# A change to a kernel

A Trainium2 kernel in raw Bass. Each change is traced through the code before it is run; then its result is given, and at the end why.

## The inputs

From the reference program:

~~~python
D_MODEL = 1024
BATCH = 1
SEQ = 2048
DEPTH = 1
DEC_BATCH = 8
DEC_SEQ = 16
PAST_LEN = 128
CHUNK = 64
D_CONV = 512
CONV_WIDTH = 31
D_SG = 512
SG_HEADS = 4
SG_HEAD_DIM = D_SG // SG_HEADS
SG_CHUNK = 128
D_MIX = D_CONV + D_SG
N_MEM = 256
X_HEADS = 4
X_HEAD_DIM = D_MODEL // X_HEADS
N_GROUPS = 4
EXPERTS_PER_GROUP = 8
N_EXPERTS = N_GROUPS * EXPERTS_PER_GROUP
TOP_K = 2
D_EXPERT = 512
MOE_BLOCK = 128
EPS = 1e-6
kernel_name = "hybrid_conv_sgmlp_memxattn_hmoe_stream_step"
~~~

The reference program's inputs, by name, type and shape:

~~~text
x_prompt: float32 [1, 2048, 1024]
x_sample: float32 [8, 16, 1024]
mem_prompt: float32 [1, 256, 1024]
state_conv: float32 [1, 8, 30, 512]
cache_mem_k: float32 [1, 8, 256, 4, 256]
cache_mem_v: float32 [1, 8, 256, 4, 256]
g_mix: float32 [1, 1024]
w_in: float32 [1, 1024, 2048]
conv_w: float32 [1, 31, 512]
conv_b: float32 [1, 512]
ln_conv_g: float32 [1, 512]
ln_conv_b: float32 [1, 512]
ln_v_g: float32 [1, 512]
ln_v_b: float32 [1, 512]
w_sg: float32 [1, 4, 128, 128]
b_sg: float32 [1, 4, 128]
w_out: float32 [1, 1024, 1024]
g_mem: float32 [1, 1024]
w_mk: float32 [1, 1024, 1024]
w_mv: float32 [1, 1024, 1024]
g_xattn: float32 [1, 1024]
w_xq: float32 [1, 1024, 1024]
w_xo: float32 [1, 1024, 1024]
g_ffn: float32 [1, 1024]
w_router_group: float32 [1, 1024, 4]
b_router_group: float32 [1, 4]
w_router_expert: float32 [1, 4, 1024, 8]
b_router_expert: float32 [1, 4, 8]
w_expert_gate: float32 [1, 32, 1024, 512]
w_expert_up: float32 [1, 32, 1024, 512]
w_expert_down: float32 [1, 32, 512, 1024]
g_final: float32 [1024]
~~~

## The kernel

This version passes the check below. Parts that the changes do not touch are left out, as marked.

~~~python
from contextlib import ExitStack, contextmanager
import numpy as np
import concourse.bass as bass
from concourse import mybir
F32 = mybir.dt.float32
I32 = mybir.dt.int32
U32 = mybir.dt.uint32
ALU = mybir.AluOpType
ACT = mybir.ActivationFunctionType
X = mybir.AxisListType.X
P = 128
D = 1024
KD = D // P
NT = 17
PT = 16
# ... lines 16 to 18 left out
TAPS = 31
# ... lines 20 to 23 left out
NG, EPG, NE = 4, 8, 32
DE = 512
KE = DE // P
TOK = NT * P
PAIRS = 2 * TOK
CAP = TOK
LANES = 2
HALF = P // LANES
EPL = NE // LANES
REG = CAP + P
EARLY = 11
STEPS_MIN = PAIRS // P
LAST = 4
QUAD = 32
QUADS = P // QUAD
# ... lines 39 to 41 left out
EXPERT_COLS = 3 * 4096
# ... lines 43 to 48 left out
        self.v, self.half, self.par = v, half, par
    def at(self, k):
        par = (self.par + k) % 2
        return Tile(self.v + k, self.half + (self.par + k - par) // 2, par)
    def exists(self, n=NT):
        return not isinstance(self.v, int) or 0 <= self.v < n
def fixed(v):
    return Tile(v, v // 2, v % 2)
def need(eng, sem, value):
    if isinstance(value, int) and value <= 0:
        return
    eng.wait_ge(sem, value)
# ... lines 61 to 69 left out
def build(nc, I, O):
# ... lines 71 to 86 left out
    with top:
        def alloc(stack):
            def sb(name, shape, dt=F32):
                return stack.enter_context(nc.sbuf_tensor(name, shape, dt))
# ... lines 91 to 98 left out
        sb, _, sem = alloc(top)
# ... lines 100 to 102 left out
        h3_d = nc.dram_tensor("h3_scratch", [TOK + P, D], F32, kind="Internal").ap()
        table_d = nc.dram_tensor("table_scratch", [NE * REG, 3], F32, kind="Internal").ap()
        ident = sb("ident", [P, P])
# ... lines 106 to 126 left out
        def settle(eng):
            eng.sem_inc(settled[eng], 1)
# ... lines 129 to 163 left out
        def turn_split(dve, dst, src):
            return dve.transpose(dst.rearrange("p k (b r) -> p b k r", r=QUAD), src.rearrange("p (b a k) -> p b k a", b=QUADS, a=QUAD))
        def row(dram, t):
            return dram[bass.ds(t.v, 1), :, :].rearrange("a p d -> (a p) d")
        with one_stage() as st:
# ... lines 169 to 211 left out
            pst = pb("a_pst", [P, 4, P])
# ... lines 213 to 229 left out
            with nc.Block() as block:
# ... lines 231 to 519 left out
                def _(dve):
                    def conv(pair_half, first, taps):
                        base = pair_half * (4 * TAPS) + first * TAPS
# ... lines 523 to 539 left out
                    def conv_sample():
                        base = (PT // 2) * 4 * TAPS
# ... lines 542 to 660 left out
                def _(pe):
                    def turn_x(t, half):
                        pe.wait_ge(S["normed"], t.v + 1)
                        need(pe, S["hT_done"], 2 * t.v + half)
                        for j in range(4):
                            k = 4 * half + j
                            last = pe.transpose(pst[:, j, :], xn[:, P * k:P * k + P], ident[:])
                        last.then_inc(S["turned"], 1)
# ... lines 669 to 852 left out
        with one_stage() as st:
# ... lines 854 to 860 left out
            pst = [pb(f"q_pst{i}", [P, 8, P]) for i in range(2)]
# ... lines 862 to 993 left out
        with one_stage() as st:
# ... lines 995 to 1013 left out
            with nc.Block() as block:
# ... lines 1015 to 1060 left out
                def _(dve):
                    dve.wait_ge(S["zeroed"], 1)
                    spread(dve.tensor_copy, qT[:], 1, "q_only")
                    for i in range(SEQS):
                        dve.wait_ge(S["kb_psum"], i + 1)
                        if i >= 4:
                            dve.wait_ge(S["s_psum"], 1)
                        dve.tensor_copy(KTs[i % 4][:, :, P:2 * P], psb[:]).then_inc(S["kb_done"], 1)
                    dve.wait_ge(S["s_psum"], 2)
                    dve.tensor_reduce(mx[:], pss[:], X, ALU.max).then_inc(S["max_done"], 1)
                    dve.wait_ge(S["max_done"], 1)
                    dve.tensor_scalar(nb[:], mx[:], -SCALE, None, ALU.mult).then_inc(S["nb_done"], 1)
                    dve.wait_ge(x1n_here[1], 16 * QUADS)
                    turn_split(dve, h2T[1][:], x1n[1][:]).then_inc(S["h2T_done"], 1)
# ... lines 1075 to 1077 left out
                    dve.tensor_tensor(prob[:], prob[:], rc[:].unsqueeze(2).to_broadcast([P, HEADS, NMEM]), ALU.mult).then_inc(S["prob_done"], 1)
                    dve.wait_ge(S["pT_psum"], 1)
                    spread(dve.tensor_copy, psa[:], 1, "pT_done")
# ... lines 1081 to 1083 left out
                def _(pe):
# ... lines 1085 to 1094 left out
                    def scores(u):
# ... lines 1096 to 1103 left out
                        last.then_inc(S["s_psum"], 1)
# ... lines 1105 to 1127 left out
                    pe.wait_ge(S["pT_done"], 4)
# ... lines 1129 to 1131 left out
                    for c in range(8):
                        last = pe.transpose(psb[:, c, :], o_tok[:, P * c:P * c + P], ident[:])
                    last.then_inc(S["oT_psum"], 1)
        def load_part(eng, e, base, n, r):
            name, k, here = (("w_expert_gate", KD, gate_here), ("w_expert_up", KD, up_here), ("w_expert_down", KE, down_here))[n]
            need(eng, here, 16 * r)
            if not isinstance(r, int):
# ... lines 1139 to 1145 stand in the diff
            x2 = [sb(f"r_x2{i}", [P, D]) for i in range(2)]
            h3 = [sb(f"r_h3{i}", [P, D]) for i in range(2)]
            h3T = sb("r_h3T", [P, KD, P])
            gf = sb("r_gffn", [P, D])
# ... lines 1150 to 1192 left out
            pst = pb("r_pst", [P, KD, P])
# ... lines 1194 to 1198 left out
            NS = STEPS_MAX + 2 * GROUP
# ... lines 1200 to 1214 left out
            at_place = sb("p_at_place", [NE, NE])
            steps_row = sb("p_steps_row", [1, 4, NS], I32)
            loads_row = sb("p_loads_row", [1, 3, NE], I32)
# ... lines 1218 to 1226 stand in the diff
            sg = x1r[1][:, 0:DE]
            hb = x1r[1][:, DE:2 * DE]
            hT = x1r[0][:, 0:KE * P].rearrange("p (k n) -> p k n", k=KE)
# ... lines 1230 to 1247 left out
            names = ("consts iotas squares1 eps1 rstd1 h2T_done s_psum max_done nb_done exp_done rc_done prob_done "
                     "p_turned pT_done o_psum x2_done squares eps rstd h3_done turned h3T_done r_psum lg_done gmax gidx gif gexp "
                     "goh lsel le8 v8 i8 i2f ef oh picked gexp2 den gate1 gate2 rank_psum rk rank slotf slot total_done ngm "
                     "nv1 pads rank2 sooner lists pad_psum pad_size padded").split()
            S = {n: sem("r_" + n) for n in names}
            x1n_here = [sem(f"r_x1n_here{i}") for i in range(2)]
            x1r_here = [sem(f"r_x1r_here{i}") for i in range(2)]
            x2_out = [sem(f"r_x2_out{i}") for i in range(2)]
# ... lines 1256 to 1262 stand in the diff
            xr_here = [sem(f"f_xr_here{i}") for i in range(2)]
            out_out = [sem(f"f_out_out{i}") for i in range(2)]
            pair_here = [sem(f"e_pair_here{i}") for i in range(2)]
            spair_here = [sem(f"e_spair_here{i}") for i in range(2)]
            x_here = [sem(f"e_x_here{i}") for i in range(2)]
# ... lines 1268 to 1285 left out
            with nc.Block() as block:
                @block.sync
                def _(sp):
# ... lines 1289 to 1297 left out
                    def store_h3(i):
                        sp.wait_ge(S["h3_done"], i + 1)
                        sp.dma_start(h3_d[P * i + P:P * i + 2 * P, :], h3[i % 2][:]).then_inc(h3_out[i % 2], 16)
# ... lines 1301 to 1303 left out
                    for s in range(NT + 1):
# ... lines 1305 to 1314 left out
                        if s == NT - 1:
                            sp.wait_ge(S["s_psum"], NT - 1)
# ... lines 1317 to 1325 left out
                    sp.dma_start(gl[:], I["g_final"].rearrange("(a d) -> a d", a=1).partition_broadcast(P).rearrange("p a d -> p (a d)")).then_inc(F["gl_here"], 16)
                    sp.wait_ge(T["loads_known"], 1)
                    with sp.Fori(0, NE - 3) as g:
# ... lines 1329 to 1331 left out
                        base = sp.value_load(loads_row[0:1, 2, bass.ds(r, 1)], min_val=0, max_val=2 * EXPERT_COLS)
                        sp.wait_ge(T["gate_done"], free)
                        settle(sp)
                        load_part(sp, e, base, 0, r)
                        sp.wait_ge(T["up_done"], free)
                        settle(sp)
                        load_part(sp, e, base, 1, r)
                        sp.wait_ge(T["down_done"], free)
                        settle(sp)
                        load_part(sp, e, base, 2, r)
                    pairs = count_pairs(sp)
                    for i in range(2):
                        sp.wait_ge(y_out[i], 16 * (pairs + 2 - i))
# ... lines 1345 to 1350 left out
                    for here in (gate_here, up_here, down_here):
                        sp.wait_ge(here, 16 * NE)
                @block.gpsimd
                def _(pool):
                    pool.iota(iota4[:], [[1, NG]], base=0, channel_multiplier=0, allow_small_or_imprecise_dtypes=True).then_inc(S["iotas"], 1)
                    pool.iota(iota32[:], [[1, NE]], base=0, channel_multiplier=0, allow_small_or_imprecise_dtypes=True).then_inc(S["iotas"], 1)
                    pool.affine_select(out=lower[:], in_=ones[:], compare_op=ALU.is_gt, fill=0.0, base=0,
                                       pattern=[[1, P]], channel_multiplier=-1).then_inc(S["iotas"], 1)
                    pool.iota(tokens_f[:], [[P, NT], [0, 2]], base=P, channel_multiplier=1, allow_small_or_imprecise_dtypes=True).then_inc(S["iotas"], 1)
                    pool.iota(bidx[:], [[0, 1]], base=0, channel_multiplier=1, allow_small_or_imprecise_dtypes=True).then_inc(S["lists"], 1)
                    for lane in range(LANES):
                        pool.iota(first_row[:, lane:lane + 1], [[0, 1]], base=EPL * REG * lane, channel_multiplier=HALF, allow_small_or_imprecise_dtypes=True).then_inc(S["lists"], 1)
                        pool.memset(last_row[:, lane:lane + 1], float(EPL * REG * (lane + 1) - HALF)).then_inc(S["lists"], 1)
                    pool.memset(zero[:], 0.0).then_inc(S["lists"], 1)
                    pool.iota(prio[:, 0:2], [[HALF + 1, 2]], base=HALF - P, channel_multiplier=0, allow_small_or_imprecise_dtypes=True).then_inc(S["lists"], 1)
                    pool.iota(prio[:, 2:EPL], [[1, EPL - 2]], base=4 * HALF - P + 2, channel_multiplier=0, allow_small_or_imprecise_dtypes=True).then_inc(S["lists"], 1)
                    pool.memset(prio[:, EPL:EPL + 1], float(EPL - P)).then_inc(S["lists"], 1)
                    pool.iota(prio[:, EPL + 1:NE], [[1, EPL - 1]], base=3 * HALF - P + EPL + 1, channel_multiplier=0, allow_small_or_imprecise_dtypes=True).then_inc(S["lists"], 1)
                    pool.memset(load[:, 1, 0:1], 1.0).then_inc(S["lists"], 1)
                    pool.iota(load[:, 2, :], [[1, NE]], base=0, channel_multiplier=0, allow_small_or_imprecise_dtypes=True).then_inc(S["lists"], 1)
                    pool.iota(load[:, 3, 0:EPL], [[0, EPL // 2], [EXPERT_COLS, 2]], base=EXPERT_COLS, channel_multiplier=0, allow_small_or_imprecise_dtypes=True).then_inc(S["lists"], 1)
                    pool.memset(load[:, 3, EPL:NE], 0.0).then_inc(S["lists"], 1)
                    pool.iota(slot_base[:], [[0, EPL // 2], [EXPERT_COLS, 2]], base=EXPERT_COLS, channel_multiplier=0).then_inc(S["lists"], 1)
                    pool.iota(place_f[:, 0, :], [[0, 2]], base=PT * P, channel_multiplier=1, allow_small_or_imprecise_dtypes=True).then_inc(S["iotas"], 1)
                    pool.iota(place_f[:, 1:NT, :], [[P, PT], [0, 2]], base=0, channel_multiplier=1, allow_small_or_imprecise_dtypes=True).then_inc(S["iotas"], 1)
                    def rms1(i):
# ... lines 1377 to 1379 left out
                        pool.tensor_scalar(rs1[:, 0:1], ss1[:], EPS, SCALE ** -2, ALU.add, ALU.mult).then_inc(S["eps1"], 1)
# ... lines 1381 to 1389 left out
                    def scatter_slots(i):
                        pool.wait_ge(S["slot"], i + 1)
                        for k in range(2):
                            settle(pool)
                            pool.indirect_dma_start(out=table_d, out_offset=bass.IndirectOffsetOnAxis(ap=slot_i[i % 2][:, k:k + 1], axis=0),
                                                    in_=val[i % 2][:, k, :], in_offset=None).then_inc(scattered[i % 2], 16)
                    def fetch_pairs(t, dst, here):
# ... lines 1397 to 1417 stand in the diff
                        settle(pool)
                        pool.indirect_dma_start(out=yb[t.par][:], out_offset=None, in_=x2_d.rearrange("t p d -> (t p) d"),
                                                in_offset=bass.IndirectOffsetOnAxis(ap=stoken[t.par][:], axis=0)).then_inc(xr_here[t.par], 16)
                    def scatter_x(t):
                        pool.wait_ge(F["added"], 2 * t.v + 2)
                        settle(pool)
                        pool.indirect_dma_start(out=x2_d.rearrange("t p d -> (t p) d"),
                                                out_offset=bass.IndirectOffsetOnAxis(ap=stoken[t.par][:], axis=0),
                                                in_=yb[t.par][:], in_offset=None).then_inc(y_out[t.par], 16)
# ... lines 1427 to 1430 left out
                    def scatter_out(t):
                        pool.wait_ge(F["scaled"], t.v + 1)
                        pool.wait_ge(F["oidx"], t.v + 1)
                        settle(pool)
                        pool.indirect_dma_start(out=O["y_p"].rearrange("b t d -> (b t) d"),
                                                out_offset=bass.IndirectOffsetOnAxis(ap=oidx[t.par][:], axis=0),
                                                in_=zb[t.par][:], in_offset=None, bounds_check=PT * P - 1, oob_is_err=False).then_inc(out_out[t.par], 16)
                    def early():
# ... lines 1439 to 1448 stand in the diff
                        if 1 <= s < NT:
                            rms1(s)
                        if s == EARLY + 4:
# ... lines 1452 to 1475 left out
                    pairs = count_pairs(pool)
                    def work(t, j=-LAST):
# ... lines 1478 to 1480 left out
                        if j < LAST - 3:
                            fetch(t.at(3))
                        if j < LAST - 1:
# ... lines 1484 to 1486 left out
                            scatter_x(t)
                        else:
# ... lines 1489 to 1497 stand in the diff
                            pool.wait_ge(F["oidx"], 2 * (pairs + LAST // 2))
                            settle(pool)
# ... lines 1500 to 1502 left out
                        if j < LAST - 1:
                            scatter_out(t)
                    expert_steps(pool, pairs, work)
                    pool.wait_ge(F["ending_scaled"], 1)
                    pool.indirect_dma_start(out=O["y_s"].rearrange("b t d -> (b t) d"),
                                            out_offset=bass.IndirectOffsetOnAxis(ap=sidx[:], axis=0),
                                            in_=zb[1][:], in_offset=None, bounds_check=P - 1, oob_is_err=False).then_inc(F["ending_rows"], 16)
                    pool.indirect_dma_start(out=O["y_p"].rearrange("b t d -> (b t) d"),
                                            out_offset=bass.IndirectOffsetOnAxis(ap=oidx[1][:], axis=0),
                                            in_=zb[1][:], in_offset=None, bounds_check=PT * P - 1, oob_is_err=False).then_inc(F["ending_rows"], 16)
                    pool.wait_ge(F["ending_rows"], 32)
                @block.scalar
                def _(act):
                    act.dma_start(gf[:], I["g_ffn"].partition_broadcast(P).rearrange("p a d -> p (a d)")).then_inc(S["consts"], 16)
# ... lines 1517 to 1521 left out
                    def pT_out(i):
                        act.wait_ge(S["p_turned"], i)
                        need(act, S["o_psum"], i)
                        act.activation(pT, pst[:], ACT.Copy).then_inc(S["pT_done"], 1)
                    def h3T_out(i):
                        act.wait_ge(S["turned"], i + 1)
                        need(act, S["r_psum"], i)
                        act.activation(h3T[:], pst[:], ACT.Copy).then_inc(S["h3T_done"], 1)
# ... lines 1530 to 1566 left out
                    def silu(t):
                        act.wait_ge(T["gate_done"], t.v + 2)
                        need(act, T["h_done"], 2 * t.v)
                        act.activation(sg[:], psg[:], ACT.Silu).then_inc(T["silu_done"], 1)
                    def hT_out(t):
# ... lines 1572 to 1581 stand in the diff
                    act.wait_ge(S["x2_done"], NT)
# ... lines 1583 to 1590 stand in the diff
                            need(act, F["squares"], 2 * t.v + m)
                            if m == 0:
                                need(act, F["summed"], t.v)
                            if not isinstance(t.v, int):
                                settle(act)
                            act.activation(junk_f, yb[t.par][:, 512 * m:512 * m + 512], ACT.Square, scale=1 / 32,
                                           accum_out=fss[:, t.par, m:m + 1]).then_inc(F["squares"], 1)
                    act.wait_ge(S["r_psum"], NT)
                    squares(fixed(0))
                    pairs = count_pairs(act)
# ... lines 1601 to 1611 stand in the diff
                        squares(t)
                    expert_steps(act, pairs, work)
                @block.vector
                def _(dve):
# ... lines 1616 to 1620 stand in the diff
                        ins.then_inc(S[name], 1)
                    def h2T_out(i):
                        need(dve, x1n_here[i % 2], 16 * QUADS * ((i - 1) // 2))
                        need(dve, S["s_psum"], i - 2)
                        turn_split(dve, h2T[i % 2][:], x1n[i % 2][:]).then_inc(S["h2T_done"], 1)
                    def softmax(i):
                        dve.wait_ge(S["s_psum"], i)
# ... lines 1628 to 1632 left out
                        dve.tensor_scalar(nb[:], mx[:], rs1[:, 1:2], -1.0, ALU.mult, ALU.mult).then_inc(S["nb_done"], 1)
# ... lines 1634 to 1637 left out
                        dve.tensor_tensor(prob[:], prob[:], rc[:].unsqueeze(2).to_broadcast([P, HEADS, NMEM]), ALU.mult).then_inc(S["prob_done"], 1)
# ... lines 1639 to 1643 left out
                    def make_h3(i):
# ... lines 1645 to 1647 left out
                        dve.scalar_tensor_tensor(out=h3[i % 2][:], in0=x2[i % 2][:], scalar=rs[:, 1:2], in1=gf[:],
                                                 op0=ALU.mult, op1=ALU.mult).then_inc(S["h3_done"], 1)
# ... lines 1650 to 1719 left out
                        n[0] += 1
                        ins.then_inc(T["link"], 1)
                        dve.wait_ge(T["link"], n[0])
# ... lines 1723 to 1735 stand in the diff
                        for m in range(2):
                            if m == 0 and not (isinstance(t.v, int) and t.v == 0):
                                dve.wait_ge(T["up_half"], t.v)
                            else:
                                dve.wait_ge(T["up_done"], t.v + 2)
                            c = slice(256 * m, 256 * m + 256)
                            up = psu[:, c] if isinstance(t.v, int) and t.v == 0 else ups[m]
                            dve.tensor_tensor(hb[:, c], up, sg[:, c], ALU.mult).then_inc(T["h_done"], 1)
                    def hT_out(t):
                        dve.wait_ge(T["h_turned"], 2 * t.v + 2)
                        dve.wait_ge(T["down_done"], t.v + 1)
                        dve.tensor_copy(hT[:, 2:4, :], psh_hi).then_inc(T["hT_hi"], 1)
                    def rows(t):
                        dve.wait_ge(spair_here[t.par], 32 * (t.half + 1))
                        need(dve, y_out[t.par], 16 * t.half)
                        need(dve, out_out[t.par], 16 * t.half)
                        dve.tensor_copy(stoken[t.par][:], spair[t.par][:, 0:1]).then_inc(T["stoken_done"], 1)
                        dve.tensor_copy(oidx[t.par][:], spair[t.par][:, 2:3]).then_inc(F["oidx"], 1)
                    def add_x(t):
                        dve.wait_ge(xr_here[t.par], 16 * (t.half + 1))
                        for m in range(2):
                            dve.wait_ge(T["down_done"] if m else T["y_half"], t.v + 1 + m)
                            c = slice(512 * m, 512 * m + 512)
                            dve.scalar_tensor_tensor(out=yb[t.par][:, c], in0=psx[:, c], scalar=spair[t.par][:, 1:2], in1=yb[t.par][:, c],
                                                     op0=ALU.mult, op1=ALU.add).then_inc(F["added"], 1)
                    def scale(t, done="scaled"):
# ... lines 1762 to 1765 left out
                        dve.scalar_tensor_tensor(out=zb[t.par][:], in0=yb[t.par][:], scalar=frs[:, t.par:t.par + 1], in1=gl[:],
                                                 op0=ALU.mult, op1=ALU.mult).then_inc(F[done], 1)
                    def pad_early():
                        dve.wait_ge(S["pad_psum"], 1)
                        dve.tensor_scalar(pad[:], psk[0:1, 64:64 + NE].rearrange("p (l e) -> p l e", l=LANES)[:, :, 0], float(HALF), float(HALF),
                                          ALU.min, ALU.subtract).then_inc(S["pad_size"], 1)
                        dve.wait_ge(S["pad_size"], 1)
# ... lines 1773 to 1781 stand in the diff
                        if s == EARLY + 4:
                            pad_early()
                            tokens(fixed(0))
                            rows(fixed(0))
# ... lines 1786 to 1824 left out
                    dve.tensor_copy(steps_row[:, 0:2, :], psp[0:1, 0:2, 0:NS]).then_inc(T["slots_known"], 1)
# ... lines 1826 to 1833 left out
                    dve.tensor_scalar(tab[:, 2:3], passed[:, 0, 0:1], float(EPL - 1), None, ALU.min).then_inc(T["listed"], 1)
                    dve.tensor_scalar(tab[:, 3:4], wanted[:], 16.0, None, ALU.mult).then_inc(T["listed"], 1)
                    dve.wait_ge(T["turned"], 2)
                    dve.tensor_copy(steps_row[:, 2:4, :], psp[0:1, 2:4, 0:NS]).then_inc(T["steps_known"], 1)
# ... lines 1838 to 1847 left out
                    dve.wait_ge(S["s_psum"], NT - 1)
# ... lines 1849 to 1854 left out
                    pairs = count_pairs(dve)
# ... lines 1856 to 1860 left out
                    def scale_sample():
# ... lines 1862 to 1864 left out
                        dve.scalar_tensor_tensor(out=sample, in0=sample, scalar=frs[:, 2:3], in1=gl[:],
                                                 op0=ALU.mult, op1=ALU.mult).then_inc(F["sample_done"], 1)
# ... lines 1867 to 1882 left out
                def _(pe):
# ... lines 1884 to 1890 left out
                    def scores(i, n):
# ... lines 1892 to 1896 left out
                                             A[:, k, 512 * n:512 * n + 512], start=(k == 0), stop=(k == KD - 1))
                        if n == 1:
                            last.then_inc(S["s_psum"], 1)
# ... lines 1900 to 1907 stand in the diff
                    def residual(i, n):
                        if n == 0:
                            need(pe, S["x2_done"], i)
                            need(pe, S["pT_done"], i)
# ... lines 1912 to 1922 left out
                    def ranks(i):
                        if i == 0:
                            pe.wait_ge(S["iotas"], 3)
                        pe.wait_ge(S["picked"], i + 1)
                        need(pe, S["total_done"], i)
                        need(pe, S["rk"], i)
                        if i > EARLY:
# ... lines 1930 to 1943 stand in the diff
                        return pe.value_load(slot_base[0:1, bass.ds(e, 1)], min_val=EXPERT_COLS, max_val=2 * EXPERT_COLS), wanted
                    def both(out, xt, base, at, start, stop, n=512):
                        pe.matmul(out[0:HALF, :], xt[:, 0:HALF], W[:, bass.ds(base + at, n)], start=start, stop=stop)
                        return pe.matmul(out[HALF:P, :], xt[:, HALF:P], W[:, at:at + n], start=start, stop=stop)
                    def turn_h(t, m):
                        pe.wait_ge(T["h_done"], 2 * t.v + m + 1)
# ... lines 1950 to 1952 left out
                        for k in (2 * m, 2 * m + 1):
                            last = pe.transpose(psh_hi[:, k - 2, :] if m else psh[:, k, :], hb[:, P * k:P * k + P], ident[:])
                        last.then_inc(T["h_turned"], 1)
# ... lines 1956 to 1962 stand in the diff
                        last.then_inc(T["gate_done"], 1)
                        pe.wait_ge(up_here, wanted)
                        need(pe, T["h_done"], 2 * t.v)
                        for m in range(2):
                            if m and isinstance(t.v, int) and t.v == 1:
                                pe.wait_ge(T["loads_known"], 1)
                            for k in range(KD):
# ... lines 1970 to 1978 stand in the diff
                        for m in range(2):
                            pe.wait_ge(T["hT_hi" if m else "hT_lo"], t.v + 1)
                            for n in range(2):
                                for k in (2 * m, 2 * m + 1):
                                    last = both(psx[:, 512 * n:512 * n + 512], hT[:, k, :], base, 8192 + 1024 * k + 512 * n, k == 0, k == KE - 1)
                                if m:
                                    last.then_inc(T["down_done" if n else "y_half"], 1)
                    def product(out, k, at, stop):
                        pe.matmul(out[0:HALF, :], xT[0][:, k, 0:HALF], W[:, EXPERT_COLS + at:EXPERT_COLS + at + 512], start=(k == 0), stop=stop)
                        return pe.matmul(out[HALF:P, :], xT[0][:, k, HALF:P], W[:, at:at + 512], start=(k == 0), stop=stop)
                    def gate_early(ks):
# ... lines 1990 to 1995 stand in the diff
                            last.then_inc(T["gate_done"], 1)
                    def up_early(ks):
                        if ks[0] == 0:
                            pe.wait_ge(up_here, 32)
                        for k in ks:
                            last = product(psu, k, 4096 + 512 * k, k == KD - 1)
                        if ks[-1] == KD - 1:
                            last.then_inc(T["up_done"], 1)
                    def turn_h_early():
                        pe.wait_ge(S["lg_done"], 2 * NT)
                        for m in range(2):
                            pe.wait_ge(T["h_done"], m + 1)
                            for k in (2 * m, 2 * m + 1):
                                last = pe.transpose(psh[:, k, :], hb[:, P * k:P * k + P], ident[:])
                            last.then_inc(T["h_turned"], 1)
                    def down_early():
# ... lines 2012 to 2015 left out
                        for n in range(2):
# ... lines 2017 to 2021 left out
                            last.then_inc(T["down_done" if n else "y_half"], 1)
# ... lines 2023 to 2027 left out
                    pe.sem_inc(T["gate_done"], 1)
                    pe.sem_inc(T["up_done"], 1)
                    pe.sem_inc(T["down_done"], 1)
                    for s in range(NT):
                        if 1 <= s - 1 < NT:
                            turn_p(s - 1)
                        if s == EARLY + 4:
                            pe.wait_ge(S["total_done"], EARLY + 1)
                            pe.wait_ge(S["rk"], EARLY + 1)
# ... lines 2037 to 2046 stand in the diff
                        if 0 <= s - 2 < NT:
                            turn_h3(s - 2)
# ... lines 2049 to 2077 left out
                    for j in range(3):
                        last = pe.matmul(psk[0:1, NE * j:NE * j + NE], cols[:, j + 1:j + 2], at_place[:], start=True, stop=True)
                    last.then_inc(T["sorted"], 1)
# ... lines 2081 to 2088 stand in the diff
_INS = ["x_prompt", "x_sample", "mem_prompt", "state_conv", "cache_mem_k", "cache_mem_v", "g_mix", "w_in", "conv_w", "conv_b",
        "ln_conv_g", "ln_conv_b", "ln_v_g", "ln_v_b", "w_sg", "b_sg", "w_out", "g_mem", "w_mk", "w_mv", "g_xattn", "w_xq",
        "w_xo", "g_ffn", "w_router_group", "b_router_group", "w_router_expert", "b_router_expert", "w_expert_gate",
        "w_expert_up", "w_expert_down", "g_final"]
_OUTS = {"y_p": (1, 2048, D), "y_s": (SEQS, SLEN, D), "state_p": (HIST, DC), "state_s": (SEQS, HIST, DC),
         "k": (NMEM, D), "v": (NMEM, D), "sgv": (P, DC)}
def kernel(**inputs):
# ... lines 2096 to 2098 left out
    arrays, I, O = {}, {}, {}
    for name in _INS:
        a = np.ascontiguousarray(inputs[name])
        arrays[f"in_{name}"] = a
        I[name] = nc.dram_tensor(f"in_{name}", a.shape, mybir.dt.from_np(a.dtype), kind="ExternalInput").ap()
    for name, shape in _OUTS.items():
        O[name] = nc.dram_tensor(f"out_{name}", shape, F32, kind="ExternalOutput").ap()
# ... lines 2106 to 2110 left out
~~~

## The check

Each version is built for the chip and then run in the instruction-level simulator with its race detector on. The run must end, and the outputs must be finite and agree with the reference within bounds. A version can fail by a data race, a semaphore race, a deadlock, NaN or inf, wrong values, a read of memory that it has not written, or a refusal by the build. The simulator fills memory that was never written with NaN and refuses most reads of bytes that still belong to an earlier tile.

## Change 1, to the kernel above

~~~diff
--- before.py
+++ after.py
@@ -1139,7 +1139,7 @@
                 settle(eng)
             dst = W[:, base + 4096 * n:base + 4096 * n + 4096] if isinstance(base, int) else W[:, bass.ds(base + 4096 * n, 4096)]
             eng.dma_start(dst.rearrange("p (k n) -> p k n", k=k),
-                          I[name][0][bass.ds(e, 1), :, :].rearrange("a (k p) n -> p (a k) n", p=P)).then_inc(here, 16)
+                          I[name][0][bass.ds(e, 1), :, :].rearrange("a (k p) n -> p (a k) n" if n == 2 else "a (p k) n -> p (a k) n", p=P)).then_inc(here, 16)
         with one_stage() as st:
             sb, pb, sem = alloc(st)
             x1r = [sb(f"r_x1r{i}", [P, D]) for i in range(2)]
@@ -1218,9 +1218,10 @@
             count = sb("p_count", [1, 1], I32)
             most = sb("p_most", [1, 1])
             most_i = sb("p_most_i", [1, 1], I32)
-            pair = [sb(f"e_pair{i}", [P, 3]) for i in range(2)]
+            pair = [sb(f"e_pair{i}", [P, QUADS, 3]) for i in range(2)]
+            quad = sb("e_quad", [P, 1])
             spair = [sb(f"e_spair{i}", [P, 3]) for i in range(2)]
-            token = [sb(f"e_token{i}", [P, 1], I32) for i in range(2)]
+            token = [sb(f"e_token{i}", [P, QUADS], I32) for i in range(2)]
             stoken = [sb(f"e_stoken{i}", [P, 1], I32) for i in range(2)]
             xg = x1n
             xT = [h2T[1], h2T[0]]
@@ -1256,7 +1257,7 @@
             h3_out = [sem(f"r_h3_out{i}") for i in range(2)]
             scattered = [sem(f"r_scattered{i}") for i in range(2)]
             e_names = ("counted listed turned placed sorted link steps_known slots_known loads_known count_known "
-                     "token_done stoken_done x_turned xT_done gate_done up_half up_done down_done y_half silu_done h_done h_turned "
+                     "token_done stoken_done xT_done gate_done up_half up_done down_done y_half silu_done h_done h_turned "
                      "hT_lo hT_hi").split()
             T = {n: sem("e_" + n) for n in e_names}
             F = {n: sem("f_" + n) for n in "gl_here squares summed rstd scaled oidx added sidx sample_here sample_square sample_sum sample_rstd sample_done sample_out ending_rows ending_scaled".split()}
@@ -1356,6 +1357,8 @@
                     pool.iota(iota32[:], [[1, NE]], base=0, channel_multiplier=0, allow_small_or_imprecise_dtypes=True).then_inc(S["iotas"], 1)
                     pool.affine_select(out=lower[:], in_=ones[:], compare_op=ALU.is_gt, fill=0.0, base=0,
                                        pattern=[[1, P]], channel_multiplier=-1).then_inc(S["iotas"], 1)
+                    for q in range(QUADS):
+                        pool.memset(quad[QUAD * q:QUAD * q + QUAD, :], float(q)).then_inc(S["iotas"], 1)
                     pool.iota(tokens_f[:], [[P, NT], [0, 2]], base=P, channel_multiplier=1, allow_small_or_imprecise_dtypes=True).then_inc(S["iotas"], 1)
                     pool.iota(bidx[:], [[0, 1]], base=0, channel_multiplier=1, allow_small_or_imprecise_dtypes=True).then_inc(S["lists"], 1)
                     for lane in range(LANES):
@@ -1397,21 +1400,29 @@
                         for lane in range(LANES):
                             base = pool.value_load(steps_row[0:1, lane, bass.ds(t.v, 1)], min_val=0, max_val=NE * REG - HALF)
                             pool.dma_start(dst[HALF * lane:HALF * lane + HALF, :], table_d[bass.ds(base, HALF), :]).then_inc(here, 16)
+                    def fetch_quad(par, lane, h, rows):
+                        pool.dma_start(pair[par][:, 2 * lane + h, :], rows.unsqueeze(0).to_broadcast([QUADS, QUAD, 3])).then_inc(pair_here[par], 16)
                     def fetch(t):
                         need(pool, T["token_done"], t.v - 1)
                         settle(pool)
-                        fetch_pairs(t, pair[t.par], pair_here[t.par])
+                        for lane in range(LANES):
+                            base = pool.value_load(steps_row[0:1, lane, bass.ds(t.v, 1)], min_val=0, max_val=NE * REG - HALF)
+                            for h in range(2):
+                                fetch_quad(t.par, lane, h, table_d[bass.ds(base + QUAD * h, QUAD), :])
                     def fetch_again(t):
                         need(pool, F["added"], 2 * t.v - 2)
                         settle(pool)
                         fetch_pairs(t, spair[t.par], spair_here[t.par])
                     def gather(t):
                         pool.wait_ge(T["token_done"], t.v + 1)
-                        need(pool, T["x_turned"], 2 * (t.v - 1))
+                        need(pool, T["xT_done"], t.v - 1)
                         settle(pool)
-                        pool.indirect_dma_start(out=xg[t.par][:], out_offset=None,
-                                                in_=h3_d[0:P * (EARLY + 2), :] if isinstance(t.v, int) and t.v == 0 else h3_d,
-                                                in_offset=bass.IndirectOffsetOnAxis(ap=token[t.par][:], axis=0)).then_inc(x_here[t.par], 16)
+                        h3_rows = h3_d[0:P * (EARLY + 2), :] if isinstance(t.v, int) and t.v == 0 else h3_d
+                        for b in range(QUADS):
+                            c = D // QUADS
+                            pool.indirect_dma_start(out=xg[t.par][:, c * b:c * b + c], out_offset=None,
+                                                    in_=h3_rows.rearrange("t (q c) -> (t q) c", q=QUADS),
+                                                    in_offset=bass.IndirectOffsetOnAxis(ap=token[t.par][:, b:b + 1], axis=0)).then_inc(x_here[t.par], 16)
                     def gather_x(t):
                         pool.wait_ge(T["stoken_done"], t.v + 1)
                         need(pool, y_out[1 - t.par], 16 * (t.half + t.par))
@@ -1439,10 +1450,11 @@
                         for i in range(2):
                             pool.wait_ge(scattered[i], 32 * ((EARLY + 2 - i) // 2))
                             pool.wait_ge(h3_out[i], 16 * ((EARLY + 2 - i) // 2))
-                        for dst, here in ((pair[0], pair_here[0]), (spair[0], spair_here[0])):
-                            for lane in range(LANES):
-                                pool.dma_start(dst[HALF * lane:HALF * lane + HALF, :],
-                                               table_d[EPL * REG * lane:EPL * REG * lane + HALF, :]).then_inc(here, 16)
+                        for lane in range(LANES):
+                            at = EPL * REG * lane
+                            for h in range(2):
+                                fetch_quad(0, lane, h, table_d[at + QUAD * h:at + QUAD * h + QUAD, :])
+                            pool.dma_start(spair[0][HALF * lane:HALF * lane + HALF, :], table_d[at:at + HALF, :]).then_inc(spair_here[0], 16)
                         pool.wait_ge(S["h2T_done"], NT - 2)
                         gather(fixed(0))
                     for s in range(NT + 3):
@@ -1489,9 +1501,9 @@
                             pool.wait_ge(F["sample_sum"], 1)
                             pool.tensor_tensor(frs[:, 2:3], fsum[:, 2:3], mhalf[:], ALU.pow).then_inc(F["sample_rstd"], 1)
                             for i in range(2):
-                                pool.wait_ge(x_here[i], 16 * (pairs + LAST // 2))
+                                pool.wait_ge(x_here[i], 16 * QUADS * (pairs + LAST // 2))
                                 settle(pool)
-                                pool.wait_ge(pair_here[i], 32 * (pairs + LAST // 2))
+                                pool.wait_ge(pair_here[i], 16 * QUADS * (pairs + LAST // 2))
                                 settle(pool)
                                 pool.wait_ge(out_out[i], 16 * (pairs + LAST // 2 - i))
                                 settle(pool)
@@ -1572,10 +1584,6 @@
                         act.wait_ge(T["h_turned"], 2 * t.v + 1)
                         act.wait_ge(T["down_done"], t.v + 1)
                         act.activation(hT[:, 0:2, :], psh[:, 0:2, :], ACT.Copy).then_inc(T["hT_lo"], 1)
-                    def xT_out(t):
-                        act.wait_ge(T["x_turned"], 2 * t.v + 1)
-                        need(act, T["up_done"], t.v)
-                        act.activation(xT[t.par][:, 0:4, :], pst[:, 0:4, :], ACT.Copy).then_inc(T["xT_done"], 1)
                     gate_exps(NT - 1)
                     act.wait_ge(S["x2_done"], NT - 1)
                     silu(fixed(0))
@@ -1583,8 +1591,6 @@
                     act.wait_ge(T["h_turned"], 2)
                     for m in range(2):
                         act.activation(hT[:, 2 * m:2 * m + 2, :], psh[:, 2 * m:2 * m + 2, :], ACT.Copy).then_inc(T["hT_hi" if m else "hT_lo"], 1)
-                    act.wait_ge(S["s_psum"], NT - 1)
-                    xT_out(fixed(1))
                     def squares(t):
                         for m in range(2):
                             act.wait_ge(F["added"], 2 * t.v + m + 1)
@@ -1601,11 +1607,7 @@
                     def work(t, j=-LAST):
                         silu(t)
                         hT_out(t)
-                        if j < LAST - 1:
-                            xT_out(t.at(1))
-                        else:
-                            act.wait_ge(T["xT_done"], 4 * (pairs + 2))
-                            settle(act)
+                        if j == LAST - 1:
                             act.wait_ge(F["sample_here"], 16)
                             act.activation(pst[:].rearrange("p k n -> p (k n)"), sample, ACT.Square, scale=1 / 32,
                                            accum_out=fss[:, 2, 0:1]).then_inc(F["sample_square"], 1)
@@ -1616,7 +1618,7 @@
                     dve.memset(lg8[:], LOW).then_inc(S["pads"], 1)
                     dve.wait_ge(S["pads"], 1)
                     dve.wait_ge(S["consts"], 16)
-                    dve.wait_ge(S["iotas"], 6)
+                    dve.wait_ge(S["iotas"], 6 + QUADS)
                     def put(ins, name):
                         ins.then_inc(S[name], 1)
                     def h2T_out(i):
@@ -1723,13 +1725,13 @@
                     def lanes(ap):
                         return ap.rearrange("p a (l e) -> p a l e", l=LANES)
                     def tokens(t):
-                        dve.wait_ge(pair_here[t.par], 32 * (t.half + 1))
-                        need(dve, x_here[t.par], 16 * t.half)
-                        dve.tensor_copy(token[t.par][:], pair[t.par][:, 0:1]).then_inc(T["token_done"], 1)
+                        dve.wait_ge(pair_here[t.par], 16 * QUADS * (t.half + 1))
+                        need(dve, x_here[t.par], 16 * QUADS * t.half)
+                        dve.tensor_scalar(token[t.par][:], pair[t.par][:, :, 0], float(QUADS), quad[:], ALU.mult, ALU.add).then_inc(T["token_done"], 1)
                     def xT_out(t):
-                        dve.wait_ge(T["x_turned"], 2 * t.v + 2)
+                        dve.wait_ge(x_here[t.par], 16 * QUADS * (t.half + 1))
                         need(dve, T["up_done"], t.v)
-                        dve.tensor_copy(xT[t.par][:, 4:8, :], pst[:, 4:8, :]).then_inc(T["xT_done"], 1)
+                        turn_split(dve, xT[t.par][:], xg[t.par][:]).then_inc(T["xT_done"], 1)
                     def hidden(t):
                         dve.wait_ge(T["silu_done"], t.v + 1)
                         need(dve, T["h_turned"], 2 * t.v)
@@ -1773,9 +1775,8 @@
                         dve.tensor_tensor(total[0:1, 0:NE:EPL], total[0:1, 0:NE:EPL], pad[:], ALU.subtract).then_inc(S["padded"], 1)
                     def xT_early():
                         dve.wait_ge(S["s_psum"], NT - 2)
-                        dve.wait_ge(T["x_turned"], 2)
-                        for m in range(2):
-                            dve.tensor_copy(xT[0][:, 4 * m:4 * m + 4, :], pst[:, 4 * m:4 * m + 4, :]).then_inc(T["xT_done"], 1)
+                        dve.wait_ge(x_here[0], 16 * QUADS)
+                        turn_split(dve, xT[0][:], xg[0][:]).then_inc(T["xT_done"], 1)
                     for s in range(NT):
                         if 1 <= s and s + 1 < NT:
                             h2T_out(s + 1)
@@ -1900,8 +1901,6 @@
                     def turn_h3(i):
                         pe.wait_ge(S["h3_done"], i + 1)
                         need(pe, S["pT_done"], min(i + 1, NT - 1))
-                        if i == NT - 3:
-                            pe.wait_ge(T["xT_done"], 2)
                         for k in range(KD):
                             last = pe.transpose(pst[:, k, :], h3[i % 2][:, P * k:P * k + P], ident[:])
                         last.then_inc(S["turned"], 1)
@@ -1930,14 +1929,6 @@
                             pe.wait_ge(S["padded"], 1)
                         pe.matmul(psk[:, 0:NE], lower[:], picked[i % 2][:], start=True, stop=False)
                         pe.matmul(psk[:, 0:NE], ones[:], total[:], start=False, stop=True).then_inc(S["rank_psum"], 1)
-                    def turn_x(t, ks):
-                        if ks[0] == 0:
-                            pe.wait_ge(x_here[t.par], 16 * (t.half + 1))
-                            need(pe, T["xT_done"], 2 * t.v)
-                        for k in ks:
-                            last = pe.transpose(pst[:, k, :], xg[t.par][:, P * k:P * k + P], ident[:])
-                        if ks[-1] in (3, 7):
-                            last.then_inc(T["x_turned"], 1)
                     def weights(t):
                         e = pe.value_load(steps_row[0:1, 2, bass.ds(t.v, 1)], min_val=0, max_val=EPL - 1)
                         wanted = pe.value_load(steps_row[0:1, 3, bass.ds(t.v, 1)], min_val=16, max_val=16 * NE)
@@ -1956,7 +1947,7 @@
                     def work(t, j=-LAST):
                         base, wanted = second if isinstance(t.v, int) and t.v == 1 else weights(t)
                         pe.wait_ge(gate_here, wanted)
-                        pe.wait_ge(T["xT_done"], 2 * t.v + 2)
+                        pe.wait_ge(T["xT_done"], t.v + 1)
                         need(pe, T["silu_done"], t.v)
                         for k in range(KD):
                             last = both(psg, xT[t.par][:, k, :], base, 512 * k, k == 0, k == KD - 1)
@@ -1970,9 +1961,6 @@
                                 last = both(ups[m], xT[t.par][:, k, :], base, 4096 + 512 * k + 256 * m, k == 0, k == KD - 1, 256)
                             last.then_inc(T["up_done" if m else "up_half"], 1)
                         turn_h(t, 0)
-                        if j < LAST - 1:
-                            turn_x(t.at(1), (0, 1, 2, 3))
-                            turn_x(t.at(1), (4, 5, 6, 7))
                         turn_h(t, 1)
                         pe.wait_ge(down_here, wanted)
                         need(pe, F["added"], 2 * t.v)
@@ -1990,6 +1978,7 @@
                         if ks[0] == 0:
                             pe.wait_ge(gate_here, 32)
                             pe.wait_ge(S["exp_done"], NT - 1)
+                            pe.wait_ge(T["xT_done"], 1)
                         for k in ks:
                             last = product(psg, k, 512 * k, k == KD - 1)
                         if ks[-1] == KD - 1:
@@ -2037,10 +2026,6 @@
                             pe.matmul(psk[:, 64:64 + NE], ones[:], total[:], start=True, stop=True).then_inc(S["pad_psum"], 1)
                         if 1 <= s < NT:
                             scores(s, 0)
-                            if s + 1 == NT:
-                                pe.wait_ge(S["pT_done"], NT - 2)
-                                turn_x(fixed(0), (0, 1, 2, 3))
-                                turn_x(fixed(0), (4, 5, 6, 7))
                             scores(s, 1)
                         if 0 <= s - 3 < NT:
                             ranks(s - 3)
@@ -2081,8 +2066,6 @@
                     pe.wait_ge(T["steps_known"], 1)
                     pairs = count_pairs(pe)
                     second = weights(fixed(1))
-                    turn_x(fixed(1), (0, 1, 2, 3))
-                    turn_x(fixed(1), (4, 5, 6, 7))
                     expert_steps(pe, pairs, work)
         r_stack.close()
         e_stack.close()
~~~

### Trace

1. Hunks in order.
- `load_part`: gate and up weights load as `(p k)`, down stays `(k p)`.
- `pair` becomes [P,4,3], `token` [P,4]; new `quad` [P,1]; `x_turned` removed.
- Pool: four `quad` memsets on `iotas`; `fetch_quad` (four DMAs per fetch on `pair_here`); `gather` becomes four indirect DMAs on `x_here` and waits on `xT_done`; `early` and the final waits rescaled to 64.
- ACT: `xT_out`, its first call, the wait `s_psum >= NT - 1` and the last-step wait `xT_done >= 4 * (pairs + 2)` with its `settle` removed.
- DVE: `iotas` wait 10; `tokens` computes 4·token + quad; `xT_out` and `xT_early` use `turn_split` from `xg` to `xT`.
- PE: `turn_x` and its calls removed, with the `xT_done >= 2` wait in `turn_h3`; `work` waits `xT_done >= t.v + 1`; `gate_early` gains `xT_done >= 1`.

2. Layout. `fetch_quad` gives `pair[p, q] = table[base_lane + 32h + p%32]` with q = 2·lane + h, so column q holds slot 32q + p%32. Then `token[p,b] = 4·tok(32b + p%32) + p//32`. Gather b fills `xg[p, 256b:256b+256]` with `h3[tok(32b + p%32), 256·(p//32) + c]`. `turn_split` reads src as (b, k, a) with column 256b + 8a + k and transposes 32×32 blocks: `xT[32Q+i, k, 32b+r] = xg[32Q+r, 256b+8i+k] = h3[tok(32b+r), 8(32Q+i)+k]`. Partition p and chunk k carry feature 8p + k, which is the row `(p k)` puts at `W[p, k]`. Column 32b + r is slot 32b + r, matching `spair`. Down weights contract over `hT`, still built by PE transposes, so `(k p)` is right there. The largest index, 4·2303 + 3 = 9215, is exact in fp32 and inside the 9216-row view; for step 0 the view has 13·128·4 = 6656 rows, scaled like the old bound.

3. Operand legality. `tensor_scalar` takes a strided fp32 input, an immediate and the SBUF pointer scalar `quad[:]`, all starting at partition 0, and writes integer values to I32. The memsets start at partitions 0, 32, 64, 96. The broadcast in `fetch_quad` is on the source, which the Trainium skill, "DMA: Bandwidth & Descriptors", allows to repeat; each destination element is named once. The offset columns `token[:, b:b + 1]` have the form of `slot_i[...][:, k:k + 1]`. SBUF growth is about 100 bytes per partition.

4. Can the `iotas` waits be met by the wrong increments? `iotas` increments are now: iota4, iota32, affine_select, 4 memsets, tokens_f, two place_f, 10 in all. DVE waits for 10, the full count, so `quad` is written before `tokens`. PE's `pe.wait_ge(S["iotas"], 3)` still counts the first three, since the memsets come after `affine_select`, and already had later increments behind it from the same queue.

5. `pair_here` and `x_here` counts. Each fetch adds 4·16 = 64; `tokens(t)` waits 64·(half+1): 64 for t=0 and t=1, 128 for t=2. Can a later fetch fill the count? `fetch(t)` needs `token_done >= t.v - 1`, so fetch(2) issues only after tokens(0) completed, which had waited for all 64. The same wait protects `pair` from being overwritten. Each gather adds 64 to `x_here`; gather(t) needs `xT_done >= t.v - 1`, meaning `xT_out(t-2)` finished reading `xg[par]`, and that op waited for the full 64·half. `tokens(t)` waits `x_here >= 64·half` before rewriting `token`. Final waits 64·(pairs+2) equal the old 16 and 32 scaled up.

6. `xT_done` now counts one per step. `xT_early` gives 1, `xT_out(t)` gives t+1, and PE `work(t)` waits t+1. `xT_out(t)` needs `up_done >= t.v`; with the initial increment, step u's up brings it to u+2, so step t-2 has finished reading `xT[par]`. `xT[1]` is `h2T[0]`, last read by scores(16); a printed `dve.wait_ge(S["s_psum"], NT - 1)` follows the listing code on DVE, and the position of the `xT_out(1)` call is among the omitted lines. `xT_early` keeps `s_psum >= 15` for `h2T[1]`. `xg[0]` is `x1n[0]`; gather(0) follows `h2T_done >= NT - 2` unchanged. No cycle appears: `xT_early` now waits on `x_here[0]`, an upstream condition of the old `x_turned`.

7. Removed PE wait in `turn_h3(NT-3)`. It protected `pst` against DVE's copy in the old `xT_early`. That copy no longer reads `pst`, so nothing is left to guard; `gate_early` gets its own `xT_done >= 1`, and `up_early` follows on PE.

8. Removed ACT waits in the last step. `act.activation(pst[:]..., sample, ACT.Square, ...)` writes all of `pst`. The old `xT_done` wait ordered it after the copies out of `pst`. The remaining users of `pst` are PE `turn_h3`/`turn_p` and ACT `pT_out`/`h3T_out`. ACT passes `act.wait_ge(S["r_psum"], NT)` before the expert loop; the last router matmul reads `h3T`, which is signalled by `h3T_done` after the last read of `pst`. That chain orders the write. Whether `psh_hi`, `ups` or `psp` alias `pst` is in omitted lines; the old `turn_x` wrote all eight chunks between `turn_h(t, 0)` and `turn_h(t, 1)` with only `x_here` and `xT_done` waits, which argues against `psh_hi` lying in `pst`.

9. The `settle(act)` that went with that wait. `settle` is a bare `sem_inc` on `settled[eng]`, placed here after a wait with a register value. In the new branch the next instructions are a constant wait on `sample_here` and the activation; `hT_out(t)` before it ends with an activation. No register-valued wait is left pending there. What `sample` aliases is omitted; its load is signalled by `sample_here`, which is still waited.

10. Removed `turn_x` waits on PE. `x_here` is now waited by DVE, and PE sees it through `xT_done`. `pT_done >= NT - 2` guarded the write of `pst` by `turn_x(0)`, which is gone; `turn_h3(i)` keeps `pT_done >= min(i+1, 16)`, and `residual` keeps `pT_done >= i`. `turn_h(t, 1)` keeps its `h_done` wait. The removed ACT wait `s_psum >= NT - 1` guarded only ACT's write to `xT[1]`.

11. Register use on Pool. `fetch` loads one `base` per lane as `fetch_pairs` does and forms `base + 32` for h=1; with `max_val = NE * REG - HALF`, the slice ends at base + 64, within the table. The number of dynamic DMAs per step rises by five; the Trainium skill does not say whether this meets a builder limit.

12. Weighing. The layout matches, every semaphore count was rescaled consistently, and each removed wait guarded an access that is gone or is ordered otherwise. The riskiest new access is DVE's `turn_split` write into `xT[t.par]` while PE may still read it, closed by `need(dve, T["up_done"], t.v)`, and the four-way gather into `xg`, closed by `need(pool, T["xT_done"], t.v - 1)`. Residual risk lies in omitted aliases of `pst` and in builder handling of the broadcast DMA. The forecast is a pass.

Verdict before the run: it passes the check (chance of passing: 69 in 100).

### Result

The version failed with a data race.

~~~text
RaceCondition: Serialization hazard (Pool instruction with Q7 core 2 writing SBUF partitions 32-47 then Pool instruction with Q7 core 0 writing SBUF partitions 32-47): the earlier instruction is Pool instruction #214 and engine Pool is only synchronized with Pool instructions through #211 when the current instruction issues; two Q7 cores both reading, or both writing, the same 16 SBUF partitions at the same time can corrupt data and hang the Pool engine (seen on trn2 hardware). Make the Pool engine wait for the earlier instruction's completion before it issues the current one.
Earlier instruction:
I-7691 :  PL TensorScalarAffineSelect out=[dt.float32@r_lower_set:[[128, 128], [1, 128]]] in=[R[Pool_zero], dt.float32@ones_set:[[128, 128], [1, 128]]] base=0 pattern=[[1, 128]] channel_multiplier=-1 compare_op=AluOpType.is_gt fill_value=nan  update:S[r_iotas]++1
Current instruction:
I-7693 :  PL Memset out=[dt.float32@e_quad_set+32:[[1, 32], [1, 1]]] mode=Const constant=1065353216  update:S[r_iotas]++1
~~~

## Trying a fix

The message names the `affine_select` into `lower`, Pool instruction #214, and the memset of `quad[32:64]`; Pool is synchronized only through #211. Q7 cores are counted from an operand's start partition. The select starts at 0, so core 2 writes partitions 32-47. The memset with q = 1 starts at 32, so core 0 writes them. No wait separates the two, and Pool's program order does not order different cores. The added `pool.memset(quad[QUAD * q:QUAD * q + QUAD, :], float(q))` sets this off. The memsets with q = 2 and 3 shift cores likewise, and the following full-height `tokens_f` iota meets them again. With the loop left in its place on Pool, a repair therefore needs a wait or an explicit drain before and after the loop. Moving the four memsets to DVE removes both crossings and leaves Pool's `iotas` sequence as before; DVE is also the only printed reader of `quad`.

~~~diff
--- before.py
+++ after.py
@@ -1258,5 +1258,5 @@
             scattered = [sem(f"r_scattered{i}") for i in range(2)]
             e_names = ("counted listed turned placed sorted link steps_known slots_known loads_known count_known "
-                     "token_done stoken_done xT_done gate_done up_half up_done down_done y_half silu_done h_done h_turned "
+                     "quad_set token_done stoken_done xT_done gate_done up_half up_done down_done y_half silu_done h_done h_turned "
                      "hT_lo hT_hi").split()
             T = {n: sem("e_" + n) for n in e_names}
@@ -1358,6 +1358,4 @@
                     pool.affine_select(out=lower[:], in_=ones[:], compare_op=ALU.is_gt, fill=0.0, base=0,
                                        pattern=[[1, P]], channel_multiplier=-1).then_inc(S["iotas"], 1)
-                    for q in range(QUADS):
-                        pool.memset(quad[QUAD * q:QUAD * q + QUAD, :], float(q)).then_inc(S["iotas"], 1)
                     pool.iota(tokens_f[:], [[P, NT], [0, 2]], base=P, channel_multiplier=1, allow_small_or_imprecise_dtypes=True).then_inc(S["iotas"], 1)
                     pool.iota(bidx[:], [[0, 1]], base=0, channel_multiplier=1, allow_small_or_imprecise_dtypes=True).then_inc(S["lists"], 1)
@@ -1619,5 +1617,8 @@
                     dve.wait_ge(S["pads"], 1)
                     dve.wait_ge(S["consts"], 16)
-                    dve.wait_ge(S["iotas"], 6 + QUADS)
+                    for q in range(QUADS):
+                        dve.memset(quad[QUAD * q:QUAD * q + QUAD, :], float(q)).then_inc(T["quad_set"], 1)
+                    dve.wait_ge(T["quad_set"], QUADS)
+                    dve.wait_ge(S["iotas"], 6)
                     def put(ins, name):
                         ins.then_inc(S[name], 1)
~~~

No printed Pool compute instruction then starts above partition 0, so the core shift is gone. `quad_set` reaches four only after all four DVE memsets, before `tokens` reads `quad`; it takes the place in the semaphore count that `x_turned` gave up, and `iotas` returns to six. The memsets have no inputs, so the two-input Vector hang does not arise. The remaining risk is a second fault behind this early one, in the split gathers, the broadcast loads or left-out users of `pst`. Chance of passing: 77 in 100.

The patched version passed the check.

The run confirms that moving the four memsets to DVE clears the report and that the check finds no second fault behind it; the patched version was not run on a chip. The patch cures the fault, since no printed Pool compute instruction starts above partition 0. It gives up no part of the new layout: `tokens` still reads `quad`, after a DVE wait on `quad_set`.

## Why change 1 failed

Two Q7 cores must not both write, or both read, the same 16 partitions at once, here even in different tensors. The rule comes from the message, which reports harm on trn2. The Trainium skill, "GPSIMD Engine Reference", adds that consecutive Pool instructions are no barrier between cores. Before the change the printed neighbours of `affine_select` all start at partition 0, so each group of 16 partitions kept one core and no wait was needed.

The trace in hindsight. Step 3 noted "The memsets start at partitions 0, 32, 64, 96" and closed on operand legality. Step 4 treated them only as increments: "the memsets come after `affine_select`". Neither asked whether back-to-back Pool instructions on different tensors need a wait, and no step compared the memsets with their Pool neighbours core by core.

The printed code showed the difference: three of the memsets are the only printed Pool compute instructions whose output starts above partition 0, and the loop sits between two full-range writes, to `lower[:]` and `tokens_f[:]`, with no `wait_ge`. That cores may run ahead of one another across Pool instructions was the cue to rank this as a risk. Step 12 named other accesses as the riskiest, left this hazard out of its residual risks, and forecast a pass that the run refuted.

The counts (10 `iotas` increments, 64 per fetch and gather, 9216 and 6656 rows) recount correctly. The fetch and gather counts and the row bounds stand unchanged in the patched version; the `iotas` count goes back to 6 there.

To carry over. When a change adds a Pool compute instruction with an operand that starts at a different partition from those of its Pool neighbours, count the Q7 cores from each operand's start. Where different cores both write, or both read, the same 16 partitions, even in different tensors, or one core reads what another wrote, a Pool wait that covers the earlier instruction's completion, or an explicit Pool drain, must separate the two.
